# A change to a kernel

A Trainium2 kernel in Tile for eight cores. Each change is traced through the code before it is run; then its result is given, and at the end why.

## The inputs

From the reference program:

~~~python
D_MODEL = 1024
BATCH = 1
SEQ = 512
DEPTH = 1
HEAD_DIM = 64
N_ATT_HEADS = 6
N_KV_GROUPS = 2
ATT_WIDTH = N_ATT_HEADS * HEAD_DIM
KV_WIDTH = N_KV_GROUPS * HEAD_DIM
N_IDX_HEADS = 8
IDX_DIM = 32
TOPK_MAX = 256
Q_BLOCK = 128
CONV_CHANNELS = 384
SHORT_CONV_K = 3
N_CROSS_HEADS = 4
CROSS_WIDTH = N_CROSS_HEADS * HEAD_DIM
MEM_LEN = 256
N_BRANCHES = 3
D_FF = 2816
FFN_CONV_K = 3
ROPE_THETA = 500000.0
ROPE_FRACTION = 4
NORM_EPS = 1e-6
PROJ_SIZES = (ATT_WIDTH, KV_WIDTH, KV_WIDTH, N_IDX_HEADS * IDX_DIM, IDX_DIM, N_IDX_HEADS,
              3 * CONV_CHANNELS, CROSS_WIDTH, N_BRANCHES * D_MODEL)
PROJ_WIDTH = sum(PROJ_SIZES)
kernel_name = "hybrid_dsa_shortconv_memxattn_convffn"
_drawn_inputs = setup_float32
def setup_float32(seed: int = 0) -> dict:
    key = jax.random.key(0)
    ks = jax.random.split(key, 20)
    def w(k, shape, fan_in):
        return jax.random.normal(k, shape, jnp.float32) * fan_in ** -0.5
    def gain(k, shape):
        return 1.0 + 0.02 * jax.random.normal(k, shape, jnp.float32)
    return {
        "x": jax.random.normal(ks[0], (BATCH, SEQ, D_MODEL), jnp.float32),
        "mem": jax.random.normal(ks[1], (BATCH, MEM_LEN, D_MODEL), jnp.float32),
        "g_mix": gain(ks[2], (DEPTH, D_MODEL)),
        "w_in": w(ks[3], (DEPTH, D_MODEL, PROJ_WIDTH), D_MODEL),
        "b_gate": 0.02 * jax.random.normal(ks[4], (DEPTH, N_BRANCHES * D_MODEL), jnp.float32),
        "conv_w_short": w(ks[5], (DEPTH, SHORT_CONV_K, CONV_CHANNELS), SHORT_CONV_K),
        "w_att_out": w(ks[6], (DEPTH, ATT_WIDTH, D_MODEL), ATT_WIDTH),
        "w_conv_out": w(ks[7], (DEPTH, CONV_CHANNELS, D_MODEL), CONV_CHANNELS),
        "w_mem_out": w(ks[8], (DEPTH, CROSS_WIDTH, D_MODEL), CROSS_WIDTH),
        "w_o": w(ks[9], (DEPTH, D_MODEL, D_MODEL), D_MODEL),
        "g_mem": gain(ks[10], (DEPTH, D_MODEL)),
        "w_mem_kv": w(ks[11], (DEPTH, D_MODEL, 2 * CROSS_WIDTH), D_MODEL),
        "g_ffn": gain(ks[12], (DEPTH, D_MODEL)),
        "w_up": w(ks[13], (DEPTH, D_MODEL, 2 * D_FF), D_MODEL),
        "conv_w_ffn": w(ks[14], (DEPTH, FFN_CONV_K, 2 * D_FF), FFN_CONV_K),
        "w_down": w(ks[15], (DEPTH, D_FF, D_MODEL), D_FF),
        "g_final": gain(ks[16], (D_MODEL,)),
    }
def setup_float32(seed=0):
    import zlib
    import numpy as np
    out = dict(_drawn_inputs(seed))
    spreads = {}
    factors = {'b_gate': 8.0, 'g_mem': 8.0, 'g_ffn': 4.328, 'g_final': 2.864}
    for name, (base, spread) in spreads.items():
        noise = np.random.default_rng([zlib.crc32(name.encode()), seed]).standard_normal(out[name].shape)
        drawn = base * np.exp(spread * noise) if base else spread * noise
        out[name] = __import__('jax').numpy.asarray(drawn.astype(out[name].dtype))
    for name, factor in factors.items():
        out[name] = (out[name] * factor).astype(out[name].dtype)
    return out
def setup_inputs():
    return {k: jnp.asarray(v).astype(jnp.bfloat16) for k, v in setup_float32(0).items()}
~~~

## The kernel

This version passes the check below. Parts that the changes do not touch are left out, as marked.

~~~python
import ml_dtypes
import numpy as np
import concourse.bass as bass
from concourse import mybir
from concourse.mybir import ActivationFunctionType as F
from concourse.mybir import AluOpType as A
AX = mybir.AxisListType.X
BF = mybir.dt.bfloat16
F32 = mybir.dt.float32
EPS = 1e-6
BIG = 1e30
T8 = 8
ROUNDS = 5
TOPK = 128
# ... lines 15 to 20 left out
    }
def _tables():
    p = np.arange(128)
# ... lines 24 to 30 stand in the diff
    btg[p[:64], p[:64] // 16] = 1.0 / 16.0
    t = (p // 16 + 1).astype(np.float64)
    sgn = np.array([-1.0, -1.0, 1.0])
    tb = np.zeros((128, 3, ROUNDS + 1))
# ... lines 35 to 41 left out
    mask = np.zeros((8, 128, 128), np.float32)
# ... lines 43 to 47 left out
        mask[c] = np.where(p[None, :] <= q[:, None], 0.0, -BIG)
# ... lines 49 to 56 left out
def kernel(tc, ins, outs):
# ... lines 58 to 65 left out
    pid = nc.sync.partition_id()
    V, S, P, PE = nc.vector, nc.scalar, nc.gpsimd, nc.tensor
    w_in = ins["w_in"][0]
    NOSYNC = mybir.DependencyInfo(mybir.DependencyClass.NoSync, mybir.DependencyReason.DATA)
    SYNC = mybir.DependencyInfo(mybir.DependencyClass.Sync, mybir.DependencyReason.DATA)
    with tc.sbuf_pool(name="sb", bufs=1) as sb, tc.psum_pool(name="ps", bufs=1) as ps:
        def T(name, shape, dt=BF, tag=None, bufs=1):
            if tag is None:
                return sb.tile(shape, dt, name=name)
            return sb.tile(shape, dt, name=name, tag=tag, bufs=bufs)
        def T5(name, shape):
            return T(name, shape, F32, tag="f512", bufs=5)
        def PS(name, tag, shape=(128, 512), dt=F32):
            bufs = {"S": 3, "a": 2, "g": 2, "t": 1}[tag]
            return ps.tile(list(shape), dt, name=name, tag=tag, bufs=bufs)
        kiT_src, kiT_all = T("kiT_src", [32, 64]), T("kiT_all", [32, 8, 64])
        hsrc, hT_all = T("hsrc", [128, 512]), T("hT_all", [128, 8, 512])
        qkT, kT_all = T("qkT", [128, 4, 4, 16]), T("kT_all", [128, 8, 64])
        kT_src = T("kT_src", [128, 64])
        vq_bf, v_all = T("vq_bf", [128, 384]), T("v_all", [128, 4, 128])
        kmT_src, kmT_all = T("kmT_src", [128, 64]), T("kmT_all", [128, 8, 64])
        vm_src, vm_all = T("vm_src", [32, 256]), T("vm_all", [128, 2, 256])
        g_src, g_all = T("g_src", [128, 8, 192]), T("g_all", [128, 8, 192])
        c_src, c_all = T("c_src", [48, 8, 64]), T("c_all", [48, 8, 64])
        h2src = [T(f"h2src{i}", [128, 256]) for i in range(2)]
# ... lines 91 to 97 stand in the diff
            if len(big) >= lag:
                tc.add_manual_dep(i.ins, big[-lag].ins.name, SYNC, reason="bounded loads in flight")
            big.append(i)
        cb = T("cb", [128, 384])
        S.dma_start(out=cb[:, 0:128], in_=cb_d[:, 0:128])
# ... lines 103 to 106 left out
        vec = T("vec", [32, 128])
        vec2 = T("vec2", [32, 128])
        zt = T("zt", [128, 512])
        V.memset(zt[:], 0.0)
        V.memset(vec[:], 0.0)
        V.memset(vec2[:], 0.0)
# ... lines 113 to 119 stand in the diff
        cf = T("cf", [128, NCF], F32)
        nc.sync.dma_start(out=cf[:], in_=cf_d[:, :])
        nc.sync.dma_start(out=cb[:, 128:384], in_=cb_d[:, 128:384])
        w_qkv = T("w_qkv", [128, 8, 640])
# ... lines 124 to 127 left out
        mask = T("mask", [128, 128])
# ... lines 129 to 158 left out
        w_ao = T("w_ao", [128, 3, 1024])
        for g in range(2):
            ld(w_ao[64 * g:64 * g + 64, :, :],
               ins["w_att_out"][0][192 * g:192 * g + 192, :].rearrange("(j d) n -> d j n", d=64))
        w_o = T("w_o", [128, 8, 1024])
        for h in range(8):
            ld(w_o[:, h, :], ins["w_o"][0][128 * h:128 * h + 128, :])
# ... lines 166 to 176 stand in the diff
            for h in range(2):
                ld(w_up[:, 4 * h:4 * h + 4, gv, :], uv[bass.ds(pid, 1), :, 4 * h:4 * h + 4, :])
        w_d = T("w_d", [128, 3, 1024], tag="wm")
# ... lines 180 to 188 stand in the diff
        NT = ROUNDS + 1
        tbc = cf[:, 276:276 + 3 * NT].rearrange("p (g k) -> p g k", g=3)
        wbc = cf[:, 276 + 3 * NT:276 + 3 * NT + 3 * ROUNDS].rearrange("p (g k) -> p g k", g=3)
# ... lines 192 to 198 stand in the diff
            def send(dst, src, **kw):
                s = sems.pop(0)
                n = cc.remote_dma_broadcast_einops(dst, src, remote_sem=s, **kw)
                return s, n, dst
            def recv(h):
                cc.wait_inc(h[0], h[1], acquire=[h[2]])
            order = tc.manual_schedule(engines={mybir.EngineType.PE})
            order.__enter__()
            def warm(n):
                dm = PS("dm", "S")
                for _ in range(n):
                    PE.matmul(dm[:], lhsT=zt[:, 0:128], rhs=zt[:], start=True, stop=True)
# ... lines 211 to 213 left out
            def rstd_of(name, ss, p0, p1):
                ms = T(name + "_ms", [128, 1], F32)
                V.tensor_scalar(out=ms[p0:p1], in0=ss, scalar1=1.0 / 1024, scalar2=EPS, op0=A.mult, op1=A.add)
                r = T(name, [128, 1], F32)
                P.tensor_tensor(out=r[p0:p1], in0=ms[p0:p1], in1=nhalf[p0:p1], op=A.pow)
                return r
            junk = T("junk", [128, 1024])
# ... lines 221 to 233 stand in the diff
                                in1=gmix[:, 4 * h:4 * h + 4].unsqueeze(2).to_broadcast([128, 4, 64]), op=A.mult)
            pi = PS("pi", "a")
            for k in range(8):
                PE.matmul(pi[0:64, 0:296], lhsT=xg[:, k, :], rhs=w_idx[:, k, :], start=k == 0, stop=k == 7)
            rt = T("rt", [64, 48], F32)
            V.tensor_scalar(out=rt[:], in0=rope[:], scalar1=rstd[0:64, :], scalar2=None, op0=A.mult)
            def do_rope(name, src, nh, half, c, s_, outs_):
                a = T(name + "_a", [64, nh, 2 * half], F32)
                b = T(name + "_b", [64, nh, 2 * half], F32)
                V.tensor_tensor(out=a[:], in0=src[:, :, 0:2 * half],
                                in1=c.unsqueeze(1).to_broadcast([64, nh, 2 * half]), op=A.mult)
                V.tensor_tensor(out=b[:, :, 0:half], in0=src[:, :, half:2 * half],
                                in1=s_[:, 0:half].unsqueeze(1).to_broadcast([64, nh, half]), op=A.mult)
                V.tensor_tensor(out=b[:, :, half:2 * half], in0=src[:, :, 0:half],
                                in1=s_[:, half:2 * half].unsqueeze(1).to_broadcast([64, nh, half]), op=A.mult)
                for o, sl in outs_:
                    V.tensor_tensor(out=o, in0=sl(a), in1=sl(b), op=A.add)
            qi_bf = T("qi_bf", [64, 9, 32])
            piv = pi[0:64, 0:288].rearrange("p (h d) -> p h d", d=32)
            S.activation(out=qi_bf[:, :, 8:32], in_=piv[:, :, 8:32], func=F.Copy, scale=rstd[0:64, :])
# ... lines 254 to 259 stand in the diff
            V.tensor_copy(kiT_src[:], ips[:, 8, :])
            h_ki = send(kiT_all[:], kiT_src[:], repeat="R p f -> S p R f")
# ... lines 262 to 278 left out
            V.tensor_tensor(out=hsrc[:].rearrange("p (k t) -> p k t", k=8), in0=hps[:],
                            in1=gmix[:].unsqueeze(2).to_broadcast([128, 8, 64]), op=A.mult)
            h_h = send(hT_all[:], hsrc[:], repeat="R p f -> S p R f")
            v1ps = PS("v1ps", "g", (128, 32), BF)
            PE.transpose(v1ps[:], vec[:, :], ident[0:32, 0:32])
# ... lines 284 to 306 stand in the diff
            WB = T("WB", [128, 3, ROUNDS], F32)
            with tc.high_priority():
                xx, rel = [None] * 4, [None] * 4
                for g in (3, 2, 1):
# ... lines 311 to 323 left out
                    PE.matmul(sc[g][:, 0:w], lhsT=wsel[:, g - 1, :], rhs=rel[g][:], start=g == 3, stop=True,
                              skip_group_check=True)
                    R_[g] = T(f"R{g}", [128, 1], F32)
                    V.tensor_reduce(out=R_[g][:], in_=sc[g][:, 0:w], axis=AX, op=A.max, apply_absolute_value=True)
                    PE.matmul(sc[g][:, w - 128:w], lhsT=ident, rhs=mask[:], start=False, stop=True, skip_group_check=True)
# ... lines 329 to 344 stand in the diff
            V.tensor_scalar(out=hbg[:], in0=bgate, scalar1=0.5, scalar2=None, op0=A.mult)
            dw = T("dw", [48, 3, 48])
# ... lines 347 to 352 stand in the diff
                    for k in range(8):
                        PE.matmul(pg[:], lhsT=w_g[:, k, 128 * j:128 * j + 128], rhs=hv[:, k], start=k == 0, stop=k == 7)
                        if k < 7:
                            yield
                    tg = T5(f"tg{j}", [128, 512])
                    S.activation(out=tg[:], in_=pg[:], func=F.Tanh, scale=0.5, bias=hbg[:, j:j + 1])
                    P.tensor_scalar(out=g_src[:, :, 64 * j:64 * j + 64], in0=tg[:].rearrange("p (s t) -> p s t", s=8),
                                    scalar1=0.5, scalar2=0.5, op0=A.mult, op1=A.add)
# ... lines 361 to 366 stand in the diff
                rstm = rstd_of("rstm", ssm[:], 0, 32)
                mps = PS("mps", "g", (128, 8, 32), BF)
                for k in range(8):
                    PE.transpose(mps[:, k, :], memr[:, k * 128:(k + 1) * 128], ident[0:32, 0:32])
# ... lines 371 to 404 left out
            def short_conv():
# ... lines 406 to 433 left out
            def memory_attention():
# ... lines 435 to 439 left out
                for hp in range(2):
                    for h2 in range(2):
                        sl = slice(64 * h2, 64 * h2 + 64)
# ... lines 443 to 450 left out
                for hp in range(2):
                    S.activation(out=pmx[:, hp, :], in_=pml[:, hp, :], func=F.Exp, scale=0.125, bias=mm[:, hp:hp + 1],
                                 accum_out=msum[:, hp:hp + 1])
# ... lines 454 to 467 left out
                for hp in range(2):
                    for h2 in range(2):
                        sl = slice(64 * h2, 64 * h2 + 64)
                        for m in range(2):
                            PE.matmul(pmo[sl, hp, :], lhsT=vm_all[:, m, 128 * hp + 64 * h2:128 * hp + 64 * h2 + 64],
                                      rhs=pmT[:, hp * 2 + m, sl], start=m == 0, stop=m == 1)
                moT = T("moT", [128, 2, 64])
                V.tensor_copy(moT[:], pmo[:])
# ... lines 476 to 482 stand in the diff
                for _ in range(n):
                    next(work, None)
            th = T("th", [128, 3, NT], F32)
# ... lines 486 to 489 left out
            last = {}
            def chain(eng, i):
                if eng in last:
                    tc.add_manual_dep(i.ins, last[eng].ins.name, NOSYNC, reason="search order")
                last[eng] = i
            def count(g, k):
                w = 128 * (g + 1)
                cur = TB[:, g - 1, 0:1] if k == 0 else th[:, g - 1, k:k + 1]
                c = cnt[:, g - 1, k:k + 1]
                if g == 3:
                    chain("V", V.tensor_scalar(out=jv[:, 0:w], in0=sc[g][:, 0:w], scalar1=cur, scalar2=0.0, op0=A.is_ge,
                                               op1=A.add, accum_out=c))
                else:
                    chain("S", S.activation(out=ja[:, 0:w], in_=sc[g][:, 0:w], func=F.Sign, bias=cur, accum_out=c))
            def vote(g, k):
                c0 = TOPK - 0.5 if g == 3 else 2 * TOPK - 0.5 - 128 * (g + 1)
                chain("V", V.tensor_scalar(out=bw[:, g - 1, k:k + 1], in0=cnt[:, g - 1, k:k + 1], scalar1=c0,
                                           scalar2=WB[:, g - 1, k:k + 1], op0=A.is_ge, op1=A.mult))
                PE.matmul(thp[g][:, k + 1:NT], lhsT=j16f,
                                     rhs=bw[:, g - 1, k:k + 1].to_broadcast([128, NT - 1 - k]),
                                     start=False, stop=k == ROUNDS - 1, skip_group_check=True)
            def step(g, k):
# ... lines 512 to 601 stand in the diff
            pym = PS("pym", "g", (128, 8, 64))
            for d in range(8):
# ... lines 604 to 613 left out
                              start=r == 0, stop=r == 7)
            mg_c = T5("mg_c", [128, 8, 64])
# ... lines 616 to 741 stand in the diff
~~~

## The check

Each version is built for the chip and then run in the instruction-level simulator with its race detector on. The run must end, and the outputs must be finite and agree with the reference within bounds. A version can fail by a data race, a semaphore race, a deadlock, NaN or inf, wrong values, a read of memory that it has not written, or a refusal by the build. The simulator fills memory that was never written with NaN and refuses most reads of bytes that still belong to an earlier tile. Tile gives a tile its slot at its first write; tiles of one tag take their slots in the order in which the code first writes them, while other ready work may be reordered; a deadlock over slots is found when the kernel is built.

## Change 1, to the kernel above

~~~diff
--- before.py
+++ after.py
@@ -24,7 +24,7 @@
     ident = np.eye(128, dtype=np.float32)
     j16 = (p[:, None] % 16 == p[None, :] % 16).astype(np.float32)
     cb = np.concatenate([ident, -ident * BIG, j16], axis=1)
-    pair = (p[:, None] % 64 == p[None, :] % 64).astype(np.float32)
+    pair = (p[:, None] % 32 == p[None, :] % 32).astype(np.float32)
     mtq = np.zeros((128, 16), np.float32)
     mtq[p, p % 16] = 1.0
     btg = np.zeros((128, 4), np.float32)
@@ -91,7 +91,8 @@
         h2_all = [T(f"h2_all{i}", [128, 8, 256]) for i in range(2)]
         d_src = [None, None]
         d_all = [T(f"d_all{i}", [128, 8, 256]) for i in range(2)]
-        o_src, o_all = T("o_src", [128, 512]), T("o_all", [128, 8, 512])
+        o_src = [T(f"o_src{i}", [128, 256]) for i in range(2)]
+        o_all = [T(f"o_all{i}", [128, 2, 4, 256]) for i in range(2)]
         big = []
         def ld(out, in_, lag=3):
             i = nc.sync.dma_start(out=out, in_=in_)
@@ -113,7 +114,8 @@
         zrow = zt[0:1, :]
         x2 = T("x2", [128, 1024])
         xv = ins["x"][0].rearrange("(b c i) d -> c b i d", b=4, c=8, i=16)
-        nc.sync.dma_start(out=vec[0:8, :], in_=ins["g_mix"][0].rearrange("(k p) -> k p", p=128))
+        gmr = T("gmr", [8, 128])
+        nc.sync.dma_start(out=gmr[:], in_=ins["g_mix"][0].rearrange("(k p) -> k p", p=128))
         nc.sync.dma_start(out=x2[0:64, :], in_=xv[bass.ds(pid, 1)])
         rope = T("rope", [64, 48], F32)
         nc.sync.dma_start(out=rope[:], in_=rope_d[bass.ds(pid, 1)])
@@ -166,11 +168,10 @@
         nc.sync.dma_start(out=vec2[0:8, :], in_=ins["g_ffn"][0].rearrange("(k p) -> k p", p=128))
         for gv in range(2):
             cw = ins["conv_w_ffn"][0][:, gv * 2816:(gv + 1) * 2816].rearrange("t (c n) -> c t n", c=8)
-            for t in range(3):
-                r0 = 8 + gv * 9 + t * 3
-                nc.sync.dma_start(out=vec2[r0:r0 + 2, :],
-                                  in_=cw[bass.ds(pid, 1), t, 0:256].rearrange("c (j p) -> c j p", p=128))
-                nc.sync.dma_start(out=vec2[r0 + 2:r0 + 3, 0:96], in_=cw[bass.ds(pid, 1), t, 256:352])
+            r0 = 8 + gv * 9
+            nc.sync.dma_start(out=vec2[r0:r0 + 6, :].rearrange("(t j) p -> t j p", j=2),
+                              in_=cw[bass.ds(pid, 1), :, 0:256].rearrange("c t (j p) -> (c t) j p", p=128))
+            nc.sync.dma_start(out=vec2[r0 + 6:r0 + 9, 0:96], in_=cw[bass.ds(pid, 1), :, 256:352])
         w_up = T("w_up", [128, 8, 2, 352])
         for gv in range(2):
             uv = ins["w_up"][0][:, gv * 2816:(gv + 1) * 2816].rearrange("(k p) (c n) -> c p k n", p=128, c=8)
@@ -180,9 +181,10 @@
         ld(w_d[:, 0, :], ins["w_down"][0][0:128, :])
         ld(w_d[:, 1, :], ins["w_down"][0][128:256, :])
         ld(w_d[0:96, 2, :], ins["w_down"][0][256:352, :])
-        gfin = T("gfin", [128, 512])
-        for h in range(2):
-            ld(gfin[64 * h:64 * h + 64, :], ins["g_final"][512 * h:512 * h + 512].partition_broadcast(64))
+        gfin = T("gfin", [128, 256])
+        for q in range(4):
+            nc.sync.dma_start(out=gfin[32 * q:32 * q + 32, :],
+                              in_=ins["g_final"][256 * q:256 * q + 256].partition_broadcast(32))
         ident, nident = cb[:, 0:128], cb[:, 128:256]
         j16b = cb[:, 256:384]
         j16f, pair, mtq, btg = cf[:, 0:128], cf[:, 128:256], cf[:, 256:272], cf[:, 272:276]
@@ -192,7 +194,7 @@
         with tc.collective(
             replica_groups=G,
             shared_outs=[kiT_all[:], hT_all[:], kT_all[:], v_all[:], kmT_all[:], vm_all[:], g_all[:], c_all[:],
-                         *[d[:] for d in h2_all], *[d[:] for d in d_all], o_all[:]],
+                         *[d[:] for d in h2_all], *[d[:] for d in d_all], *[d[:] for d in o_all]],
             sems=14,
         ) as cc:
             sems = list(cc.sems)
@@ -221,13 +223,14 @@
             ss = T("ss", [128, 1], F32)
             S.activation(out=junk[0:64], in_=x2[0:64, :], func=F.Square, accum_out=ss[0:64])
             rstd = rstd_of("rstd", ss[0:64], 0, 64)
-            vps = PS("vps", "t", (128, 64), BF)
-            PE.transpose(vps[:, 0:8], vec[0:8, :], ident[0:8, 0:8])
-            gmix = T("gmix", [128, 8], F32)
-            V.tensor_copy(gmix[:], vps[:, 0:8])
             xps = PS("xps", "a", (128, 8, 64), BF)
             for k in range(8):
                 PE.transpose(xps[:, k, :], x2[0:64, k * 128:(k + 1) * 128], ident[0:64, 0:64])
+            vps = PS("vps", "t", (128, 64), BF)
+            PE.transpose(vps[:, 0:8], gmr[:], ident[0:8, 0:8])
+            gmix = T("gmix", [128, 8], F32)
+            V.tensor_copy(gmix[:], vps[:, 0:8])
+            warm(1)
             xg = T("xg", [128, 8, 64])
             for h in range(2):
                 V.tensor_tensor(out=xg[:, 4 * h:4 * h + 4], in0=xps[:, 4 * h:4 * h + 4],
@@ -254,6 +257,7 @@
             do_rope("ri", piv, 9, 4, rt[:, 32:40], rt[:, 40:48], [(qi_bf[:, :, 0:8], lambda z: z[:])])
             wi = T("wi", [64, 8], F32)
             V.tensor_scalar(out=wi[:], in0=pi[0:64, 288:296], scalar1=rstd[0:64, :], scalar2=None, op0=A.mult)
+            warm(3)
             ips = PS("ips", "a", (32, 9, 64), BF)
             for h in [8] + list(range(8)):
                 PE.transpose(ips[:, h, :], qi_bf[:, h, :], ident[0:64, 0:64])
@@ -284,23 +288,8 @@
             vt = T("vt", [128, 32], F32)
             V.tensor_copy(vt[:], v1ps[:])
             gmem, bgate, wsc = vt[:, 8:16], vt[:, 16:19], vt[:, 19:22]
-            S.activation(out=junk[64:128], in_=x2[64:128, :], func=F.Square, accum_out=ss[64:128])
-            rstdb = rstd_of("rstdb", ss[64:128], 64, 128)
-            pq = PS("pq", "a")
-            pv = PS("pv", "g")
-            for k in range(8):
-                PE.matmul(pq[0:64, :], lhsT=xg[:, k, :], rhs=w_qkv[:, k, 0:512], start=k == 0, stop=k == 7)
-                PE.matmul(pv[64:128, 0:128], lhsT=xg[:, k, :], rhs=w_qkv[:, k, 512:640], start=k == 0, stop=k == 7)
-            qkp = T("qkp", [64, 4, 2, 64])
-            pqv = pq[0:64, :].rearrange("p (h d) -> p h d", d=64)
-            S.activation(out=qkp[:, 3, :, 16:64], in_=pqv[:, 6:8, 16:64], func=F.Copy, scale=rstd[0:64, :])
-            S.activation(out=qkp[:, 0:3, :, 16:64], in_=pqv[:, 0:6, 16:64].rearrange("p (g j) d -> p j g d", g=2),
-                         func=F.Copy, scale=rstd[0:64, :])
-            do_rope("ra", pqv, 8, 8, rt[:, 0:16], rt[:, 16:32],
-                    [(qkp[:, 3, :, 0:16], lambda z: z[:, 6:8, :]),
-                     (qkp[:, 0:3, :, 0:16], lambda z: z[:, 0:6, :].rearrange("p (g j) d -> p j g d", g=2))])
-            S.activation(out=vq_bf[64:128, 0:128], in_=pv[64:128, 0:128], func=F.Copy, scale=rstdb[64:128, :])
             recv(h_ki)
+            recv(h_h)
             kin = kiT_all[:].rearrange("p r (b i) -> p b r i", b=4)
             sc, R_, thp = [None] * 4, [None] * 4, [None] * 4
             TB = T("TB", [128, 3, NT], F32)
@@ -329,16 +318,6 @@
                     V.tensor_scalar(out=R_[g][:], in0=R_[g][:], scalar1=1.0001, scalar2=1e-30, op0=A.mult, op1=A.add)
                     V.tensor_scalar(out=TB[:, g - 1, :], in0=tbc[:, g - 1, :], scalar1=R_[g][:], scalar2=None, op0=A.mult)
                     V.tensor_scalar(out=WB[:, g - 1, :], in0=wbc[:, g - 1, :], scalar1=R_[g][:], scalar2=None, op0=A.mult)
-            kps = PS("kps", "g", (128, 4, 64), BF)
-            for j in (3, 0, 1, 2):
-                PE.transpose(kps[:, j, :], qkp[:, j].rearrange("p g d -> p (g d)"), ident[0:64, 0:64])
-            V.tensor_copy(kT_src[:], kps[:, 3, :])
-            V.tensor_copy(qkT[:].rearrange("p b j i -> p j b i"), kps[:].rearrange("p j (b i) -> p j b i", b=4))
-            h_v = send(v_all[:], vq_bf[64:128, 0:128], repeat="R (b i) f -> S (R i) b f", sizes=dict(b=4, i=16))
-            h_k = send(kT_all[:], kT_src[:], repeat="R p f -> S p R f")
-            recv(h_h)
-            recv(h_v)
-            recv(h_k)
             hv = hT_all[:].rearrange("p r (k t) -> p k r t", k=8)
             hn = hT_all[:].rearrange("p r (k b i) -> p k b r i", k=8, b=4)
             hbg = T("hbg", [128, 3], F32)
@@ -347,6 +326,36 @@
             for t in range(3):
                 V.tensor_scalar(out=dw[:, t, :], in0=ident[0:48, 0:48], scalar1=wsc[0:48, t:t + 1], scalar2=None, op0=A.mult)
             hd = {}
+            kn = kT_all[:].rearrange("p r (b i) -> p b r i", b=4)
+            pts, prs, dgs = [None] * 4, [None] * 4, [None] * 4
+            S.activation(out=junk[64:128], in_=x2[64:128, :], func=F.Square, accum_out=ss[64:128])
+            rstdb = rstd_of("rstdb", ss[64:128], 64, 128)
+            def qkv():
+                pq = PS("pq", "g")
+                pv = PS("pv", "g")
+                for k in range(8):
+                    PE.matmul(pq[0:64, :], lhsT=xg[:, k, :], rhs=w_qkv[:, k, 0:512], start=k == 0, stop=k == 7)
+                    PE.matmul(pv[64:128, 0:128], lhsT=xg[:, k, :], rhs=w_qkv[:, k, 512:640], start=k == 0, stop=k == 7)
+                    if k < 7:
+                        yield
+                qkp = T("qkp", [64, 4, 2, 64])
+                pqv = pq[0:64, :].rearrange("p (h d) -> p h d", d=64)
+                S.activation(out=qkp[:, 3, :, 16:64], in_=pqv[:, 6:8, 16:64], func=F.Copy, scale=rstd[0:64, :])
+                S.activation(out=qkp[:, 0:3, :, 16:64], in_=pqv[:, 0:6, 16:64].rearrange("p (g j) d -> p j g d", g=2),
+                             func=F.Copy, scale=rstd[0:64, :])
+                do_rope("ra", pqv, 8, 8, rt[:, 0:16], rt[:, 16:32],
+                        [(qkp[:, 3, :, 0:16], lambda z: z[:, 6:8, :]),
+                         (qkp[:, 0:3, :, 0:16], lambda z: z[:, 0:6, :].rearrange("p (g j) d -> p j g d", g=2))])
+                S.activation(out=vq_bf[64:128, 0:128], in_=pv[64:128, 0:128], func=F.Copy, scale=rstdb[64:128, :])
+                yield
+                kps = PS("kps", "g", (128, 4, 64), BF)
+                for j in (3, 0, 1, 2):
+                    PE.transpose(kps[:, j, :], qkp[:, j].rearrange("p g d -> p (g d)"), ident[0:64, 0:64])
+                V.tensor_copy(kT_src[:], kps[:, 3, :])
+                V.tensor_copy(qkT[:].rearrange("p b j i -> p j b i"), kps[:].rearrange("p j (b i) -> p j b i", b=4))
+                hd["v"] = send(v_all[:], vq_bf[64:128, 0:128], repeat="R (b i) f -> S (R i) b f", sizes=dict(b=4, i=16))
+                hd["k"] = send(kT_all[:], kT_src[:], repeat="R p f -> S p R f")
+                yield
             def gates():
                 for j in range(3):
                     pg = PS(f"pg{j}", "g")
@@ -361,6 +370,53 @@
                     if j == 2:
                         hd["g"] = send(g_all[:], g_src[:], rearrange="R p S f -> S p R f")
                     yield
+            def logits(g):
+                w = 128 * (g + 1)
+                lg = PS(f"lg{g}", "a")
+                for hg in range(2):
+                    sl = slice(64 * hg, 64 * hg + 64)
+                    PE.matmul(lg[sl, 0:w], lhsT=qkT[sl, g].rearrange("p j i -> p (j i)"), rhs=kn[sl, 0:g + 1],
+                              start=True, stop=False, skip_group_check=True)
+                if g == 0:
+                    PE.matmul(lg[:, 0:128], lhsT=ident, rhs=mask[:], start=False, stop=True, skip_group_check=True)
+                return lg
+            def attend_a(g, lg):
+                w = 128 * (g + 1)
+                if g:
+                    nm = T(f"nm{g}", [128, w], tag="rn", bufs=3)
+                    if g == 3:
+                        V.tensor_scalar(out=nm[:], in0=sc[g][:, 0:w], scalar1=th[:, g - 1, ROUNDS:NT], scalar2=None,
+                                        op0=A.is_lt)
+                    else:
+                        V.tensor_scalar(out=nm[:], in0=sc[g][:, 0:w], scalar1=th[:, g - 1, ROUNDS:NT], scalar2=0.0,
+                                        op0=A.add, op1=A.is_lt)
+                    PE.matmul(lg[:, 0:w], lhsT=nident, rhs=nm[:], start=False, stop=True, skip_group_check=True)
+                mx = T(f"mx{g}", [128, 1], F32)
+                V.tensor_reduce(out=mx[:], in_=lg[:, 0:w], axis=AX, op=A.max)
+                V.tensor_scalar(out=mx[:], in0=mx[:], scalar1=-0.125, scalar2=None, op0=A.mult)
+                pr = T(f"pr{g}", [128, w])
+                sm = T(f"sm{g}", [128, 1], F32)
+                S.activation(out=pr[:], in_=lg[:, 0:w], func=F.Exp, scale=0.125, bias=mx[:], accum_out=sm[:])
+                V.reciprocal(out=sm[:], in_=sm[:])
+                dg = T(f"dg{g}", [128, 128])
+                V.tensor_scalar(out=dg[:], in0=ident, scalar1=sm[:], scalar2=None, op0=A.mult)
+                prs[g], dgs[g] = pr, dg
+            def attend_b(g):
+                pt = PS(f"pt{g}", "S" if g else "g", (128, 4, 128))
+                for b in range(g + 1):
+                    PE.matmul(pt[:, b, :], lhsT=prs[g][:, 128 * b:128 * b + 128], rhs=dgs[g][:], start=True, stop=True)
+                prT = T(f"prT{g}", [128, g + 1, 128])
+                S.copy(prT[:], pt[:, 0:g + 1, :])
+                pts[g] = prT
+            def first_block():
+                recv(hd["v"])
+                recv(hd["k"])
+                lg0 = logits(0)
+                attend_a(0, lg0)
+                hd["lg1"] = logits(1)
+                yield
+                attend_b(0)
+                yield
             def memory_kv():
                 ssm = T("ssm", [32, 1], F32)
                 S.activation(out=junk[0:32, :], in_=memr[:], func=F.Square, accum_out=ssm[:])
@@ -476,7 +532,7 @@
                 hd["moT"] = moT
                 yield
             def chained():
-                for f in (gates, memory_kv, short_conv, memory_attention):
+                for f in (qkv, gates, first_block, memory_kv, short_conv, memory_attention):
                     yield from f()
             work = chained()
             def fill(n):
@@ -512,90 +568,64 @@
                 chain("V", V.tensor_tensor(out=th[:, g - 1, k + 1:k + 2], in0=thp[g][:, k + 1:k + 2],
                                            in1=TB[:, g - 1, k + 1:k + 2], op=A.add))
             if True:
+                NF = 4
                 for k in range(ROUNDS):
                     count(3, k)
                     if k:
-                        step(1, k - 1)
+                        step(2, k - 1)
+                    count(1, k)
                     count(2, k)
-                    count(1, k)
                     vote(3, k)
+                    vote(1, k)
+                    fill(NF)
+                    step(3, k)
                     vote(2, k)
-                    fill(2)
-                    step(3, k)
-                    vote(1, k)
-                    fill(2)
-                    step(2, k)
-                step(1, ROUNDS - 1)
-            kn = kT_all[:].rearrange("p r (b i) -> p b r i", b=4)
-            def logits(g):
-                w = 128 * (g + 1)
-                lg = PS(f"lg{g}", "a")
-                for hg in range(2):
-                    sl = slice(64 * hg, 64 * hg + 64)
-                    PE.matmul(lg[sl, 0:w], lhsT=qkT[sl, g].rearrange("p j i -> p (j i)"), rhs=kn[sl, 0:g + 1],
-                              start=True, stop=False, skip_group_check=True)
-                if g == 0:
-                    PE.matmul(lg[:, 0:128], lhsT=ident, rhs=mask[:], start=False, stop=True, skip_group_check=True)
-                return lg
-            pts, prs, dgs = [None] * 4, [None] * 4, [None] * 4
-            def attend_a(g, lg):
-                w = 128 * (g + 1)
-                if g:
-                    nm = T(f"nm{g}", [128, w], tag="rn", bufs=3)
-                    if g == 3:
-                        V.tensor_scalar(out=nm[:], in0=sc[g][:, 0:w], scalar1=th[:, g - 1, ROUNDS:NT], scalar2=None,
-                                        op0=A.is_lt)
-                    else:
-                        V.tensor_scalar(out=nm[:], in0=sc[g][:, 0:w], scalar1=th[:, g - 1, ROUNDS:NT], scalar2=0.0,
-                                        op0=A.add, op1=A.is_lt)
-                    PE.matmul(lg[:, 0:w], lhsT=nident, rhs=nm[:], start=False, stop=True, skip_group_check=True)
-                mx = T(f"mx{g}", [128, 1], F32)
-                V.tensor_reduce(out=mx[:], in_=lg[:, 0:w], axis=AX, op=A.max)
-                V.tensor_scalar(out=mx[:], in0=mx[:], scalar1=-0.125, scalar2=None, op0=A.mult)
-                pr = T(f"pr{g}", [128, w])
-                sm = T(f"sm{g}", [128, 1], F32)
-                S.activation(out=pr[:], in_=lg[:, 0:w], func=F.Exp, scale=0.125, bias=mx[:], accum_out=sm[:])
-                V.reciprocal(out=sm[:], in_=sm[:])
-                dg = T(f"dg{g}", [128, 128])
-                V.tensor_scalar(out=dg[:], in0=ident, scalar1=sm[:], scalar2=None, op0=A.mult)
-                prs[g], dgs[g] = pr, dg
-            def attend_b(g):
-                pt = PS(f"pt{g}", "S", (128, 4, 128))
-                for b in range(g + 1):
-                    PE.matmul(pt[:, b, :], lhsT=prs[g][:, 128 * b:128 * b + 128], rhs=dgs[g][:], start=True, stop=True)
-                prT = T(f"prT{g}", [128, g + 1, 128])
-                S.copy(prT[:], pt[:, 0:g + 1, :])
-                pts[g] = prT
+                    fill(NF)
+                    step(1, k)
+                step(2, ROUNDS - 1)
+            while "lg1" not in hd:
+                fill(1)
             lg3 = logits(3)
+            with tc.high_priority():
+                attend_a(1, hd["lg1"])
+                fill(3)
+                attend_a(3, lg3)
+            fill(3)
+            with tc.high_priority():
+                attend_b(1)
             lg2 = logits(2)
             fill(2)
             with tc.high_priority():
-                attend_a(3, lg3)
-            fill(3)
-            with tc.high_priority():
                 attend_a(2, lg2)
-            fill(6)
-            lg1 = logits(1)
-            with tc.high_priority():
-                attend_a(1, lg1)
+            fill(5)
+            oT = T("oT", [128, 3, 64])
+            def weighted(c):
+                pao = PS(f"pao{c}", "t", (128, 3, 32))
+                for g in (2 * c + 1, 2 * c):
+                    for hg in range(2):
+                        sl = slice(64 * hg, 64 * hg + 64)
+                        for b in range(g + 1):
+                            PE.matmul(pao[sl, :, 16 * (g % 2):16 * (g % 2) + 16], lhsT=v_all[:, b, sl],
+                                      rhs=pts[g][:, b, 64 * hg:64 * hg + 48], start=b == 0, stop=b == g,
+                                      skip_group_check=True)
+                V.tensor_copy(oT[:, :, 32 * c:32 * c + 32], pao[:])
+            with tc.high_priority():
+                weighted(0)
                 attend_b(3)
             fill(4)
-            lg0 = logits(0)
-            with tc.high_priority():
-                attend_a(0, lg0)
+            with tc.high_priority():
                 attend_b(2)
-            fill(4)
-            with tc.high_priority():
-                attend_b(1)
-                attend_b(0)
             fill(100)
+            with tc.high_priority():
+                weighted(1)
             v2ps = PS("v2ps", "g", (128, 32), BF)
             PE.transpose(v2ps[:], vec2[:, :], ident[0:32, 0:32])
             vt2 = T("vt2", [128, 32], F32)
             V.tensor_copy(vt2[:], v2ps[:])
             gffn = vt2[:, 0:8]
             def wf(gv, t, j):
-                return vt2[:, 8 + gv * 9 + t * 3 + j:9 + gv * 9 + t * 3 + j]
+                r = 8 + gv * 9 + (t * 2 + j if j < 2 else 6 + t)
+                return vt2[:, r:r + 1]
             recv(hd["g"])
             gt = g_all[:].rearrange("p r (j t) -> p (r j) t", j=3)
             moT = hd["moT"]
@@ -616,126 +646,146 @@
             V.tensor_tensor(out=mg_c[:], in0=pyc[:], in1=gt[:, 8:16, :], op=A.mult)
             mg_cm = T("mg_cm", [128, 8, 64])
             V.tensor_tensor(out=mg_cm[:], in0=mg_c[:], in1=mg_m[:], op=A.add)
-            px = PS("px", "S")
-            hs = [slice(0, 64), slice(64, 128)]
-            def rows(lhsT, rhs, start):
-                for h in range(2):
-                    PE.matmul(px[hs[h], :], lhsT=lhsT, rhs=rhs[:, 512 * h:512 * h + 512], start=start, stop=False,
-                              skip_group_check=True)
-            rows(ident[0:64, 0:64], x2[0:64, :], True)
-            for k in range(8):
-                rows(mg_cm[:, k, :], w_o[:, k, :], False)
-            pao = PS("pao", "t", (128, 3, 64))
-            for g in (0, 3, 2, 1):
-                for hg in range(2):
-                    sl = slice(64 * hg, 64 * hg + 64)
-                    for b in range(g + 1):
-                        PE.matmul(pao[sl, :, 16 * g:16 * g + 16], lhsT=v_all[:, b, sl],
-                                  rhs=pts[g][:, b, 64 * hg:64 * hg + 48], start=b == 0, stop=b == g, skip_group_check=True)
-            oT = T("oT", [128, 3, 64])
-            V.tensor_copy(oT[:], pao[:])
-            pya = PS("pya", "a", (128, 8, 64))
+            px = [PS(f"px{c}", "S") for c in range(2)]
             mg_a = T("mg_a", [128, 8, 64])
-            for h in range(2):
-                for d in range(4 * h, 4 * h + 4):
+            def rows(c, lhsT, rhs):
+                for q in range(4):
+                    PE.matmul(px[c][32 * q:32 * q + 32, 0:256], lhsT=lhsT, rhs=rhs[:, 256 * q:256 * q + 256],
+                              start=False, stop=False, skip_group_check=True)
+            def base(c):
+                PE.matmul(px[c][:, 0:256], lhsT=zt[:, 0:128], rhs=zt[:, 0:256], start=True, stop=False, skip_group_check=True)
+                rows(c, ident[0:64, 32 * c:32 * c + 32], x2[0:64, :])
+                for k in range(8):
+                    rows(c, mg_cm[:, k, 32 * c:32 * c + 32], w_o[:, k, :])
+            def selected(c):
+                pya = PS(f"pya{c}", "a", (128, 8, 32))
+                for d in range(8):
                     for j in range(3):
-                        PE.matmul(pya[:, d, :], lhsT=w_ao[:, j, 128 * d:128 * d + 128], rhs=oT[:, j, :],
+                        PE.matmul(pya[:, d, :], lhsT=w_ao[:, j, 128 * d:128 * d + 128], rhs=oT[:, j, 32 * c:32 * c + 32],
                                   start=j == 0, stop=j == 2)
-                ks = slice(4 * h, 4 * h + 4)
-                V.tensor_tensor(out=mg_a[:, ks], in0=pya[:, ks], in1=gt[:, ks, :], op=A.mult)
-            for k in range(8):
-                rows(mg_a[:, k, :], w_o[:, k, :], False)
-            ss2 = T("ss2", [128, 1], F32)
-            sq2 = S.activation(out=junk[:, 0:512], in_=px[:], func=F.Square, accum_out=ss2[:])
-            xb = T("xb", [128, 512])
-            V.tensor_copy(xb[:], px[:])
-            pp2 = PS("pp2", "t", (128, 4))
-            PE.matmul(pp2[:, 0:1], lhsT=pair, rhs=ss2[:], start=True, stop=True)
-            rst2 = rstd_of("rst2", pp2[:, 0:1], 0, 128)
-            dg2 = T("dg2", [128, 128])
-            V.tensor_scalar(out=dg2[:], in0=ident, scalar1=rst2[:], scalar2=None, op0=A.mult)
+                V.tensor_tensor(out=mg_a[:, :, 32 * c:32 * c + 32], in0=pya[:], in1=gt[:, 0:8, 32 * c:32 * c + 32], op=A.mult)
+            def total(c):
+                for k in range(8):
+                    rows(c, mg_a[:, k, 32 * c:32 * c + 32], w_o[:, k, :])
+            ss2 = T("ss2", [128, 2], F32)
+            xb = T("xb", [128, 2, 256])
+            dg2 = T("dg2", [128, 2, 128])
+            gfv = gffn.rearrange("p (q c) -> p c q", q=4)
+            sq2, h_h2 = [None] * 2, [None] * 2
+            def norm_a(c):
+                sq2[c] = S.activation(out=junk[:, 0:256], in_=px[c][:, 0:256], func=F.Square, accum_out=ss2[:, c:c + 1])
+                V.tensor_copy(xb[:, c, :], px[c][:, 0:256])
+            def norm_b(c):
+                pp = PS(f"pp{c}", "t", (128, 4))
+                PE.matmul(pp[:, 0:1], lhsT=pair, rhs=ss2[:, c:c + 1], start=True, stop=True)
+                rst = rstd_of(f"rst2{c}", pp[:, 0:1], 0, 128)
+                V.tensor_scalar(out=dg2[:, c, :], in0=ident, scalar1=rst[:], scalar2=None, op0=A.mult)
+            def norm_c(c):
+                hp_ = PS(f"hp{c}", "g", (128, 2, 4, 32))
+                for e in range(2):
+                    PE.matmul(hp_[:, e].rearrange("p q t -> p (q t)"), lhsT=xb[:, c, 128 * e:128 * e + 128], rhs=dg2[:, c, :],
+                              start=True, stop=True)
+                V.tensor_tensor(out=h2src[c][:].rearrange("p (e q t) -> p e q t", e=2, q=4), in0=hp_[:],
+                                in1=gfv.unsqueeze(3).to_broadcast([128, 2, 4, 32]), op=A.mult)
+                h_h2[c] = send(h2_all[c][:], h2src[c][:], repeat="R p f -> S p R f")
+            base(0)
+            with tc.high_priority():
+                selected(0)
+                total(0)
+                norm_a(0)
+            base(1)
+            with tc.high_priority():
+                norm_b(0)
+                selected(1)
+                norm_c(0)
+                total(1)
+                norm_a(1)
+                norm_b(1)
             pre = S.preload_act_table(F.Silu)
-            tc.add_manual_dep(pre.ins, sq2.ins.name, NOSYNC, reason="behind the last use of the exp set")
-            gfv = gffn.rearrange("p (h c) -> p c h", h=2)
-            h_h2 = []
-            for q in range(2):
-                hp_ = PS(f"hp{q}", "ga"[q], (128, 2, 2, 64))
-                for c in range(2):
-                    cc_ = 2 * q + c
-                    PE.matmul(hp_[:, c].rearrange("p h t -> p (h t)"), lhsT=xb[:, 128 * cc_:128 * cc_ + 128], rhs=dg2[:],
-                              start=True, stop=True)
-                V.tensor_tensor(out=h2src[q][:].rearrange("p (c h t) -> p c h t", c=2, h=2), in0=hp_[:],
-                                in1=gfv[:, 2 * q:2 * q + 2, :].unsqueeze(3).to_broadcast([128, 2, 2, 64]), op=A.mult)
-                h_h2.append(send(h2_all[q][:], h2src[q][:], repeat="R p f -> S p R f"))
-            warm(12)
-            h2n = {}
-            for q in range(2):
-                recv(h_h2[q])
-                v_ = h2_all[q][:].rearrange("p r (c h b i) -> p c h b r i", c=2, h=2, b=4)
-                for c in range(2):
-                    for h in range(2):
-                        h2n[4 * h + 2 * q + c] = v_[:, c, h]
-            korder = [0, 1, 4, 5, 2, 3, 6, 7]
-            act = []
-            for j, m in enumerate((128, 128, 96)):
-                pu = []
-                for gv in range(2):
-                    p_ = PS(f"pu{j}{gv}", "aga"[j] if gv == 0 else "agg"[j])
-                    for n, k in enumerate(korder):
-                        PE.matmul(p_[0:m, :], lhsT=w_up[:, k, gv, 128 * j:128 * j + m], rhs=h2n[k],
-                                  start=n == 0, stop=n == 7)
-                    pu.append(p_)
-                c0 = T5(f"c0{j}", [128, 512])
-                S.activation(out=c0[0:m, :], in_=pu[0][0:m, :], func=F.Copy, scale=wf(0, 2, j)[0:m])
-                V.scalar_tensor_tensor(out=c0[0:m, 1:512], in0=pu[0][0:m, 0:511], scalar=wf(0, 1, j)[0:m],
-                                       in1=c0[0:m, 1:512], op0=A.mult, op1=A.add)
-                V.scalar_tensor_tensor(out=c0[0:m, 2:512], in0=pu[0][0:m, 0:510], scalar=wf(0, 0, j)[0:m],
-                                       in1=c0[0:m, 2:512], op0=A.mult, op1=A.add)
-                sg = T(f"sg{j}", [128, 512], tag="sg", bufs=2)
-                S.activation(out=sg[0:m, :], in_=c0[0:m, :], func=F.Silu)
-                tp = T(f"tp{j}", [128, 3, 512], tag="tp", bufs=2)
-                for t in (2, 1, 0):
-                    S.activation(out=tp[0:m, t, :], in_=pu[1][0:m, :], func=F.Copy, scale=wf(1, t, j)[0:m])
-                V.tensor_tensor(out=tp[0:m, 2, 1:512], in0=tp[0:m, 2, 1:512], in1=tp[0:m, 1, 0:511], op=A.add)
-                V.tensor_tensor(out=tp[0:m, 2, 2:512], in0=tp[0:m, 2, 2:512], in1=tp[0:m, 0, 0:510], op=A.add)
-                av = T(f"act{j}", [128, 8, 64])
-                V.tensor_tensor(out=av[0:m].rearrange("p s (b i) -> p b s i", b=4),
-                                in0=sg[0:m, :].rearrange("p (b s i) -> p b s i", b=4, s=8),
-                                in1=tp[0:m, 2, :].rearrange("p (b s i) -> p b s i", b=4, s=8), op=A.mult)
-                act.append((av, m))
-            h_d = []
-            for c in range(2):
+            tc.add_manual_dep(pre.ins, sq2[1].ins.name, NOSYNC, reason="behind the last use of the exp set")
+            warm(2)
+            with tc.high_priority():
+                norm_c(1)
+            warm(4)
+            tails = T("tails", [128, 6, 2], F32)
+            act = [[], []]
+            def up(c):
+                recv(h_h2[c])
+                v_ = h2_all[c][:].rearrange("p r (e q b i) -> p e q b r i", e=2, q=4, b=2)
+                for j, m in enumerate((128, 128, 96)):
+                    pu = []
+                    for gv in range(2):
+                        p_ = PS(f"pu{c}{j}{gv}", "ag"[gv])
+                        if c == 0:
+                            V.memset(p_[0:m, 0:2], 0.0)
+                        else:
+                            V.tensor_copy(p_[0:m, 0:2], tails[0:m, 2 * j + gv, :])
+                        for k in range(8):
+                            PE.matmul(p_[0:m, 2:258], lhsT=w_up[:, k, gv, 128 * j:128 * j + m], rhs=v_[:, k % 2, k // 2],
+                                      start=k == 0, stop=k == 7, skip_group_check=True)
+                        if c == 0:
+                            V.tensor_copy(tails[0:m, 2 * j + gv, :], p_[0:m, 256:258])
+                        pu.append(p_)
+                    c0 = T(f"c0{c}{j}", [128, 256], F32, tag="c0", bufs=3)
+                    S.activation(out=c0[0:m, :], in_=pu[0][0:m, 2:258], func=F.Copy, scale=wf(0, 2, j)[0:m])
+                    for t in (1, 0):
+                        V.scalar_tensor_tensor(out=c0[0:m, :], in0=pu[0][0:m, t:t + 256], scalar=wf(0, t, j)[0:m],
+                                               in1=c0[0:m, :], op0=A.mult, op1=A.add)
+                    sg = T(f"sg{c}{j}", [128, 256], tag="sg", bufs=3)
+                    S.activation(out=sg[0:m, :], in_=c0[0:m, :], func=F.Silu)
+                    tp = T(f"tp{c}{j}", [128, 3, 256], tag="tp", bufs=3)
+                    for t in (2, 1, 0):
+                        S.activation(out=tp[0:m, t, :], in_=pu[1][0:m, t:t + 256], func=F.Copy, scale=wf(1, t, j)[0:m])
+                    V.tensor_tensor(out=tp[0:m, 2, :], in0=tp[0:m, 2, :], in1=tp[0:m, 1, :], op=A.add)
+                    V.tensor_tensor(out=tp[0:m, 2, :], in0=tp[0:m, 2, :], in1=tp[0:m, 0, :], op=A.add)
+                    av = T(f"act{c}{j}", [128, 8, 32])
+                    V.tensor_tensor(out=av[0:m].rearrange("p s (b i) -> p b s i", b=2),
+                                    in0=sg[0:m, :].rearrange("p (b s i) -> p b s i", b=2, s=8),
+                                    in1=tp[0:m, 2, :].rearrange("p (b s i) -> p b s i", b=2, s=8), op=A.mult)
+                    act[c].append((av, m))
+            h_d, h_o = [None] * 2, [None] * 2
+            def down(c):
                 d_src[c] = T(f"d_src{c}", [128, 8, 256], tag=("wi", "wqc")[c])
-                pd = [PS(f"pd{c}{i}", ("SStg", "aagS")[c][i], (128, 2, 256)) for i in range(4)]
                 for i in range(4):
+                    pd = PS(f"pd{c}{i}", "Stga"[i] if c == 0 else "aSgt"[i], (128, 2, 256))
                     for e in range(2):
-                        s_ = 2 * i + e
-                        for h in range(2):
-                            for j, (av, m) in enumerate(act):
-                                PE.matmul(pd[i][hs[h], e, :], lhsT=av[0:m, s_, :],
-                                          rhs=w_d[0:m, j, 512 * h + 256 * c:512 * h + 256 * c + 256],
-                                          start=j == 0, stop=j == 2, skip_group_check=True)
+                        for j, (av, m) in enumerate(act[c]):
+                            for q in range(4):
+                                PE.matmul(pd[32 * q:32 * q + 32, e, :], lhsT=av[0:m, 2 * i + e, :],
+                                          rhs=w_d[0:m, j, 256 * q:256 * q + 256], start=j == 0, stop=j == 2,
+                                          skip_group_check=True)
                     if i % 2 == 0:
-                        S.copy(d_src[c][:, 2 * i:2 * i + 2, :], pd[i][:])
+                        S.copy(d_src[c][:, 2 * i:2 * i + 2, :], pd[:])
                     else:
-                        V.tensor_copy(d_src[c][:, 2 * i:2 * i + 2, :], pd[i][:])
-                h_d.append(send(d_all[c][:], d_src[c][:], rearrange="R p S f -> S p R f"))
-            for c in range(2):
+                        V.tensor_copy(d_src[c][:, 2 * i:2 * i + 2, :], pd[:])
+                h_d[c] = send(d_all[c][:], d_src[c][:], rearrange="R p S f -> S p R f")
+            ss3 = T("ss3", [128, 2], F32)
+            ov = outs[0][0].rearrange("(c b p) d -> c b p d", c=2, b=2)
+            def finish(c):
                 recv(h_d[c])
                 for r in range(8):
-                    PE.matmul(px[:, 256 * c:256 * c + 256], lhsT=ident, rhs=d_all[c][:, r, :], start=False, stop=r == 7,
+                    PE.matmul(px[c][:, 0:256], lhsT=ident, rhs=d_all[c][:, r, :], start=False, stop=r == 7,
                               skip_group_check=True)
-            ss3 = T("ss3", [128, 1], F32)
-            S.activation(out=junk[:, 0:512], in_=px[:], func=F.Square, accum_out=ss3[:])
-            pp3 = PS("pp3", "t", (128, 4))
-            PE.matmul(pp3[:, 0:1], lhsT=pair, rhs=ss3[:], start=True, stop=True)
-            rst3 = rstd_of("rst3", pp3[:, 0:1], 0, 128)
+                S.activation(out=junk[:, 0:256], in_=px[c][:, 0:256], func=F.Square, accum_out=ss3[:, c:c + 1])
+                pp = PS(f"pq{c}", "t", (128, 4))
+                PE.matmul(pp[:, 0:1], lhsT=pair, rhs=ss3[:, c:c + 1], start=True, stop=True)
+                rst = rstd_of(f"rst3{c}", pp[:, 0:1], 0, 128)
+                V.scalar_tensor_tensor(out=o_src[c][:], in0=px[c][:, 0:256], scalar=rst[:], in1=gfin[:],
+                                       op0=A.mult, op1=A.mult)
+                sem, n = sems.pop(0), 0
+                for q in range(4):
+                    n += cc.remote_dma_broadcast_einops(o_all[c][:, :, q, :], o_src[c][32 * q:32 * q + 32, :], remote_sem=sem,
+                                                        repeat="R (b i) f -> S (R i) b f", sizes=dict(b=2, i=16))
+                h_o[c] = (sem, n, o_all[c][:])
+            up(0)
+            up(1)
+            down(0)
+            down(1)
+            finish(0)
+            finish(1)
             order.__exit__(None, None, None)
-            ov = outs[0][0].rearrange("(b r i) (h f) -> h b i r f", b=4, r=8, h=2)
-            V.scalar_tensor_tensor(out=o_src[:], in0=px[:], scalar=rst3[:], in1=gfin[:], op0=A.mult, op1=A.mult)
-            h_o = send(o_all[:], o_src[:], repeat="R p f -> S p R f")
-            recv(h_o)
-            for h in range(2):
-                for b in range(4):
-                    p0 = 64 * h + 16 * b
-                    (nc.sync if h == 0 else nc.scalar).dma_start(out=ov[h, b], in_=o_all[p0:p0 + 16])
+            for c in range(2):
+                recv(h_o[c])
+                for b in range(2):
+                    (nc.sync if b == 0 else nc.scalar).dma_start(
+                        out=ov[c, b], in_=o_all[c][:, b].rearrange("p q f -> p (q f)"))
~~~

### Trace

1. Hunks in order. `pair` becomes mod 32. `o_src`/`o_all` become pairs, `[128,256]` and `[128,2,4,256]`. `g_mix` lands in new tile `gmr`. The conv-weight loads into `vec2` go from six to two per `gv`... in a new row order. `gfin` becomes `[128,256]`. `shared_outs` takes two `o_all`, with `sems=14` unchanged. `vps` moves after `xps`, with `warm(1)` and `warm(3)` added (tag S). The q/k/v block becomes generator `qkv` (`pq` moves to tag g); `recv(h_h)` moves up. `logits`, `attend_a`, `attend_b` move up and `first_block` is new. The search order changes, NF=4. The tail is split into two 32-row chunks: `px[c]`, `pao{c}`, `pya{c}`, `hp{c}`, `pu{c}{j}{gv}`, `tails`, `pd{c}{i}`, `finish`.

2. Semaphores. Sends are ki, h, v, k, km, vm, g, c: 8. Add h2 twice and d twice: 12. `finish` pops one per chunk: 14, equal to `sems=14`. The four sends of a chunk share one popped semaphore, and `n +=` sums their counts, so the wait asks for the total; no intermediate value is waited on. Closed.

3. `gmr`. The DMA writes all eight rows before the transpose reads `gmr[:]`. `vec[0:8]` now keeps its memset zeros, and `v1ps` output is used only from column 8 (`vt[:, 8:16]`). No NaN arises there.

4. Conv weights. `vec2[r0:r0+6,:].rearrange("(t j) p -> t j p", j=2)` writes row r0+2t+j; `wf` reads `8+gv*9+t*2+j`, or `6+t` for j=2, written by `vec2[r0+6:r0+9, 0:96]`. For gv=1, r0=17 and the last row is 25, below 32. The indices agree. The question is the destination pattern: dim 0 steps two partitions, and dim 1 steps one partition. The Trainium skill (DMA: Bandwidth & Descriptors) states that an SBUF-side pattern whose non-leading dim steps whole partitions builds and runs but mis-addresses on the chip. Rows t and j together are six contiguous partitions, so a lowering that folds them gives an ordinary pattern; the source cannot fold, though. Flat addressing puts every byte in its intended row. The printed lines do not settle which reading the simulator takes, so this stays an open hazard.

5. Generator counts. `qkv` yields 7+1+1=9 times, `gates` 3×8=24. `first_block` sets `lg1` on the 34th `next` and runs `attend_b(0)` on the 35th. The search makes 5×2×4=40 calls, so `lg1` and `pts[0]` exist at its end; the `while` makes no trip. Calls 36 to 40 enter `memory_kv`. `th` is bound before any fill.

6. Search dependencies. k=0: counts 3, 1, 2 read TB; votes 3, 1; step 3; vote 2; step 1. k=2: `count(3,2)` follows `step(3,1)`; `step(2,1)` precedes `count(2,2)`; `step(1,1)` ended the previous trip before `count(1,2)`. Last: `step(2,4)` stands after the loop. Each step reads a PE vote earlier in the PE order, so the chain has no cycle.

7. Slots during the search. `sc` for three groups lives past the loop; if those are tag S, `pt0` must avoid S, and the code gives it `"g"`. `pq` and `pv` take both g slots; `kps` follows their readers. `lg0` and `lg1` take both a slots; `lg0` is released by `attend_a(0)` before `lg3`. `pt1` follows `attend_a(1)`, and `pt3` and `pt2` follow the masks of groups 3 and 2. The tags of `memory_kv` past `mps` and of `thp` are left out.

8. Attention output. `weighted(0)` uses g=1 then 0, `weighted(1)` 3 then 2; each pts is set earlier. Columns 16*(g%2) with 3×16 outputs match `pts[...][64*hg:64*hg+48]`. Groups in the bank run one after another, so a later `start` clears bits of finished sums only.

9. `px[c]`. `base` first writes zeros over all 128 partitions with `start=True`, setting bits for columns 0:256. The quadrant matmuls then use `start=False` at partitions 0, 32, 64, 96, M=32, and accumulate. DVE and ACT reads do not clear bits, so `finish` adds `d_all` through `ident` correctly. Two S slots stay held; `dm`, `pd00`, `pd11` share the third in turn.

10. Norm. Rows are 32q+t; `pair` mod 32 adds the four q parts of a token. `gfv[p,e,q]` is gffn column 2q+e, and `up` uses `v_[:, k%2, k//2]`, feature 128(2q+e)=128k. Consistent.

11. FFN conv. `p_` columns 0:2 get zeros at c=0, or `tails` at c=1; the matmul fills 2:258. Tap t reads t:t+256, so t=0 is two tokens back. `tails` takes columns 256:258, tokens 254 and 255. Order (b r i) is token order. The matmul's bit clear does not erase columns 0:2, since the Trainium skill (PSUM) says only bits are cleared. The fp32 writes are legal for VectorE.

12. Down and output. `pd` finishes e=0 for all q before e=1 starts. The a, g, t slots it takes are freed by earlier readers; `d_src` reuses tags whose weights are spent. `o_all` partition is 16R+i, b local; `ov[c,b]` row p=16R+i gives token (2c+b)*128+p, matching `xv`. `gfin` row 32q holds features from 256q, matching `px`.

13. Weighing. Semaphores, shapes, accumulation and slot order close on the printed lines. The riskiest new access is the split-partition write to `vec2`: its flat rows match `wf`, yet the skill's warning leaves some chance of wrong addresses. Next come unseen tags in `memory_kv` now running during the search. The forecast is a pass, with moderate confidence.

Verdict before the run: it passes the check (chance of passing: 69 in 100).

### Result

The version read memory that it had not written, or went out of bounds.

~~~text
concourse.bass_interp.WorkerFailure: Worker process crashed during simulation: 1 (exit code 1), 2 (exit code 1), 3 (exit code 1), 4 (exit code 1), 5 (exit code 1), 6 (exit code 1), 7 (exit code 1), 8 (exit code 1)
Worker 1 raised ValueError: vec2_137: access pattern [[256, 3], [1, 256]] at element offset 1024, with 2-byte elements, spans bytes [0, 512) of each partition, counted from the tensor's first byte there, but the tensor's bytes there are [0, 256). On trn2 a run past the end does not wrap into the next partition: it lands on whatever is allocated after the tensor in the same one. Keep the access inside the tensor, or allocate one tensor that covers the whole range
(The other workers' errors are in this exception's `raised`, and on stderr.)
~~~

## Trying a fix

Step 4 left this hazard open: offset 1024 is row 8, so gv=0's `vec2[r0:r0+6, :]` view. `[[256, 3], [1, 256]]` steps two 128-element rows, then runs 512 bytes where a partition has 256. Each load needs one row per partition; j-major order supplies that, and `wf` must follow.

~~~diff
--- before.py
+++ after.py
@@ -170,7 +170,7 @@
             cw = ins["conv_w_ffn"][0][:, gv * 2816:(gv + 1) * 2816].rearrange("t (c n) -> c t n", c=8)
             r0 = 8 + gv * 9
-            nc.sync.dma_start(out=vec2[r0:r0 + 6, :].rearrange("(t j) p -> t j p", j=2),
-                              in_=cw[bass.ds(pid, 1), :, 0:256].rearrange("c t (j p) -> (c t) j p", p=128))
-            nc.sync.dma_start(out=vec2[r0 + 6:r0 + 9, 0:96], in_=cw[bass.ds(pid, 1), :, 256:352])
+            for j, m in enumerate((128, 128, 96)):
+                nc.sync.dma_start(out=vec2[r0 + 3 * j:r0 + 3 * j + 3, 0:m],
+                                  in_=cw[bass.ds(pid, 1), :, 128 * j:128 * j + m])
         w_up = T("w_up", [128, 8, 2, 352])
         for gv in range(2):
@@ -625,5 +625,5 @@
             gffn = vt2[:, 0:8]
             def wf(gv, t, j):
-                r = 8 + gv * 9 + (t * 2 + j if j < 2 else 6 + t)
+                r = 8 + gv * 9 + j * 3 + t
                 return vt2[:, r:r + 1]
             recv(hd["g"])
~~~

Each destination now steps one partition in dim 0 and stays within 256 bytes; each source has three taps, like the 96-column load already present. Rows 8 to 25 are each written once, and `wf` reads `j * 3 + t`. Three loads per `gv` replace two. The build had already passed, so slots are unlikely trouble, but the crash may have hidden a race or a wrong value in the split tail, such as the seeded PSUM columns. Chance of passing: 76 in 100.

The patched version passed the check.

The run confirms that one row per partition, with `wf` reading j-major rows, clears the refusal, and that no race or wrong value was hidden behind it; it was not run on a chip. The patch cures the fault and adds no order between instructions. It gives up one merge: three loads per `gv`, where the change had two and the kernel before it six.

## Why change 1 failed

The deciding rule is in the Trainium skill (DMA: Bandwidth & Descriptors), and the message agrees: an SBUF-side DMA takes its partition from dim 0 alone. Before the change, `vec2[r0:r0 + 2, :]` kept j in dim 0, one row per step.

On a chip this harms. For gv=0 the j=1 taps would land on whatever follows `vec2` in partitions 8, 10 and 12. Rows 9, 11 and 13 would keep their memset zeros, so `wf` would read zero taps (not run).

The trace in hindsight. Step 4 reached the right line and the right rule, then let it go. It said "Flat addressing puts every byte in its intended row" and "The printed lines do not settle which reading the simulator takes". The skill page it cited does settle the addressing for trn2: the run goes on past the row in the same partition.

Step 4 also weighed a fold of t and j, which are six contiguous partitions, and rightly added that the source cannot fold them. The fold that does occur is j with p. Multiplying out its length, 2×128 elements of 2 bytes, against one row of `vec2` would have shown the overrun.

Step 13 then ranked a documented fault as "some chance of wrong addresses" and forecast a pass. Step 3, on `gmr`, and the yield counts of step 5 hold on recount. The trace named no second fault; its unease about unseen tags is not borne out, since the patched version passes.

To carry over. When a change merges DMAs by splitting the partition dim of an SBUF view, write out its [step, count] pairs: if the dims after the first together reach past one row, by a step of a whole row taken more than once or by a folded run such as `[1, 256]` over a 128-element row, the access leaves the tensor inside the partition.
